# A change to a kernel

A Trainium2 kernel in raw Bass. Each change is traced through the code before it is run; then its result is given, and at the end why.

## The inputs

From the reference program:

~~~python
D_MODEL = 1024
BATCH = 1
SEQ = 256
DEPTH = 2
N_MEM = 256
MLA_HEADS = 4
MLA_Q_RANK = 256
MLA_KV_RANK = 128
MLA_NOPE_DIM = 64
MLA_ROPE_DIM = 32
MLA_V_DIM = 64
FOX_HEADS = 6
FOX_HEAD_DIM = 64
FOX_GATE_BIAS_MEAN = 3.0
DIL_HEADS = 6
DIL_HEAD_DIM = 64
DILATED_PAIRS = ((128, 1), (512, 4), (2048, 16))
D_MIX = MLA_HEADS * MLA_V_DIM + FOX_HEADS * FOX_HEAD_DIM + DIL_HEADS * DIL_HEAD_DIM
IN_SPLITS = (MLA_Q_RANK, MLA_KV_RANK, MLA_ROPE_DIM,
             3 * FOX_HEADS * FOX_HEAD_DIM, FOX_HEADS,
             3 * DIL_HEADS * DIL_HEAD_DIM)
IN_COLS = sum(IN_SPLITS)
XATTN_HEADS = 4
N_EXPERTS = 16
N_GROUPS = 4
EXPERTS_PER_GROUP = N_EXPERTS // N_GROUPS
TOP_K = 2
D_EXPERT = 256
ROPE_THETA = 10000.0
Q_BLOCK = 128
DIL_BLOCK = 64
NORM_EPS = 1e-5
NEG_INF = -1e30
DEEPNORM_ALPHA = (2 * DEPTH) ** 0.25
DEEPNORM_BETA = (8 * DEPTH) ** -0.25
kernel_name = "hybrid_mla_fox_dilated_moe_deepnorm"
~~~

The reference program's inputs, by name, type and shape:

~~~text
x: float32 [1, 256, 1024]
mem: float32 [1, 256, 1024]
positions: int32 [1, 256]
w_in: float32 [2, 1024, 2726]
b_forget: float32 [2, 6]
mla_q_gain: float32 [2, 256]
mla_kv_gain: float32 [2, 128]
mla_w_uq: float32 [2, 256, 384]
mla_w_ukv: float32 [2, 128, 512]
w_mix_out: float32 [2, 1024, 1024]
ln_mix_g: float32 [2, 1024]
ln_mix_b: float32 [2, 1024]
xattn_w_q: float32 [2, 1024, 1024]
xattn_w_kv: float32 [2, 1024, 2048]
xattn_w_o: float32 [2, 1024, 1024]
ln_mem_g: float32 [2, 1024]
ln_mem_b: float32 [2, 1024]
router_w: float32 [1024, 16]
router_bias: float32 [16]
expert_w_gate: float32 [2, 16, 1024, 256]
expert_w_up: float32 [2, 16, 1024, 256]
expert_w_down: float32 [2, 16, 256, 1024]
ln_ffn_g: float32 [2, 1024]
ln_ffn_b: float32 [2, 1024]
~~~

## The kernel

This version passes the check below. Parts that the changes do not touch are left out, as marked.

~~~python
from contextlib import ExitStack
import numpy as np
import concourse.bass as bass
from concourse import mybir
F32 = mybir.dt.float32
F32R = mybir.dt.float32r
I32 = mybir.dt.int32
ALU = mybir.AluOpType
ACT = mybir.ActivationFunctionType
AX = mybir.AxisListType.X
P = 128
MLA_H, FOX_H, DIL_H, X_H = 4, 6, 6, 4
HD = 64
ROPE = 32
MLA_D, FOX_D, DIL_D = 96, 66, 64
QR, KVR = 256, 128
NE, NG, EPG, DE = 16, 4, 4, 256
# ... lines 18 to 24 left out
    def __init__(self, sem, per, ahead=0):
        self.sem, self.per, self.ahead = sem, per, ahead
    def at(self, layer, count):
        return layer * self.per + (self.ahead + count)
# ... lines 29 to 36 stand in the diff
            subs += [(l, name, j) for j in js]
        for e in range(NE):
# ... lines 39 to 42 left out
def build(nc, x, mem, positions, w_in, b_forget, mla_q_gain, mla_kv_gain, mla_w_uq, mla_w_ukv, w_mix_out,
          ln_mix_g, ln_mix_b, xattn_w_q, xattn_w_kv, xattn_w_o, ln_mem_g, ln_mem_b, router_w, router_bias,
          expert_w_gate, expert_w_up, expert_w_down, ln_ffn_g, ln_ffn_b, out):
    _, T, DM = x.shape
    L = w_in.shape[0]
    TT = T // P
    KC = DM // P
    assert TT == 2 and KC == 8 and mem.shape[1] == T
    ALPHA = float((2 * L) ** 0.25)
    HEADS = MLA_H + FOX_H + DIL_H
# ... lines 53 to 74 stand in the diff
        landed_value.append(slot_total[i % RAW])
    def between(l, first, end):
        return range(index[l, *first], index[l, *end])
# ... lines 78 to 83 left out
    with ExitStack() as ctx:
        base = -(-nc.sbuf_base // 64) * 64
        place = [base]
        def sb(name, shape, dt=F32, at=None):
            size = int(np.prod(shape[1:])) * 4
            size = -(-size // 64) * 64
            if at is None:
                at = place[0]
                place[0] += size
            return nc.alloc_sbuf_tensor_at(name, shape, dt, offset=at), at + size
        raw, _ = sb("raw", [P, RAW, 1024])
        w_split, _ = sb("w_split", [P, 2, SPL, 1024], F32R)
        w_hi, w_lo = w_split[:, 0, :, :], w_split[:, 1, :, :]
        xs, _ = sb("xs", [P, TT, DM])
        xT_at = place[0]
        xT_hi, _ = sb("xT_hi", [P, KC, T], F32R)
        xT_lo, _ = sb("xT_lo", [P, KC, T], F32R)
        memT_hi, _ = sb("memT_hi", [P, KC, T], F32R)
        memT_lo, _ = sb("memT_lo", [P, KC, T], F32R)
        gb, _ = sb("gb", [P, 2, DM])
        ident, _ = sb("ident", [P, P])
        causal, _ = sb("causal", [P, 2 * P])
        dilmask, _ = sb("dilmask", [P, 2 * P])
        dilcount, _ = sb("dilcount", [P, 2 * P])
        upto, _ = sb("upto", [P, P], F32R)
        ones, _ = sb("ones", [P, P], F32R)
        cosb, _ = sb("cosb", [P, TT, 32])
        sinb, _ = sb("sinb", [P, TT, 32])
        gains, _ = sb("gains", [P, QR + KVR])
        bforget, _ = sb("bforget", [P, FOX_H])
        rbias, _ = sb("rbias", [P, NE])
        mhalf, _ = sb("mhalf", [P, 4])
        nmean, _ = sb("nmean", [P, 1])
        st, _ = sb("st", [P, 8, 4])
        mx, _ = sb("mx", [P, HEADS + X_H, TT])
        nmx, _ = sb("nmx", [P, HEADS + X_H, TT])
        sm, _ = sb("sm", [P, HEADS + X_H, TT])
        sm1, _ = sb("sm1", [P, HEADS, TT])
        ri, _ = sb("ri", [P, HEADS + X_H, TT])
        gates, _ = sb("gates", [P, TT, NE])
        earlier, _ = sb("earlier", [P, EPG, EPG])
        desc4, _ = sb("desc4", [P, TT * NG])
        iota, _ = sb("iota", [P, P])
        ing_r, _ = sb("ing", [P, TT * NG], F32R)
        ing = ing_r[:, :].bitcast(F32)
        g4, _ = sb("g4", [P, TT, EPG])
        posg, _ = sb("posg", [P, TT, NG])
        pos1, _ = sb("pos1", [P, TT])
        gs, _ = sb("gs", [P, NE])
        fl, _ = sb("fl", [P, 2 * NG + 2])
        flag, _ = sb("flag", [1, 2], I32)
        work = place[0]
        mixT_hi, _ = sb("mixT_hi", [P, KC, T], F32R)
        mixT_lo, _ = sb("mixT_lo", [P, KC, T], F32R)
        mq, _ = sb("mq", [P, TT, MLA_H, MLA_D])
        q_work = place[0]
        mk, _ = sb("mk", [P, TT, MLA_H, MLA_D])
        mv, _ = sb("mv", [P, TT, MLA_H, HD])
        fq, _ = sb("fq", [P, TT, FOX_H, FOX_D])
        fk, _ = sb("fk", [P, TT, FOX_H, FOX_D])
        fv, _ = sb("fv", [P, TT, FOX_H, HD])
        dq, _ = sb("dq", [P, TT, DIL_H, HD])
        dk, _ = sb("dk", [P, TT, DIL_H, HD])
        dv, _ = sb("dv", [P, TT, DIL_H, HD])
        kv_work = place[0]
        kTx, _ = sb("kTx", [P, KC, T])
        vx, _ = sb("vx", [P, TT, DM])
        head_work = place[0]
        qkT, _ = sb("qkT", [P, 2, 4 * P])
        p_sb, _ = sb("p_sb", [P, 2, 4 * P])
        pT, _ = sb("pT", [P, 2, 4 * P])
        used = place[0]
        junk, _ = sb("junk", [P, DM], at=head_work)
        lat, _ = sb("lat", [P, TT, QR + KVR], at=head_work)
        latT_hi, e2 = sb("latT_hi", [P, 3, T], F32R, at=kv_work)
        latT_lo, e3 = sb("latT_lo", [P, 3, T], F32R, at=e2)
        rot, e5 = sb("rot", [P, 2, 2, TT * DIL_H * 32], at=kv_work + 8192)
# ... lines 161 to 167 stand in the diff
        xg_lo, m2 = sb("xg_lo", [P, KC, NG, P], F32R, at=m0)
        y_hi, m3 = sb("y_hi", [P, NG, DM], F32R, at=m2)
        y_lo, m4 = sb("y_lo", [P, NG, DM], F32R, at=m3)
        sel, m5 = sb("sel", [P, TT, NG * P], F32R, at=m4)
# ... lines 172 to 177 stand in the diff
        xT_end = xT_at + 4 * 2 * KC * T
        selT, m1a = sb("selT", [P, NG, T], F32R, at=xT_at)
# ... lines 180 to 187 left out
        ov_y, o4 = sb("ov_y", [P, DM], at=o3)
        ov_sel, o5 = sb("ov_sel", [P, TT, P], at=m4)
        ov_selT, o6 = sb("ov_selT", [P, T], at=o5)
# ... lines 191 to 193 left out
        mem_tok, _ = sb("mem_tok", [P, TT, DM], at=work)
# ... lines 195 to 205 left out
        bank = [ctx.enter_context(nc.psum_tensor(f"bank{i}", [P, 512], F32)) for i in range(8)]
        B_QK, B_S, B_PT, B_O = bank[4], bank[5], bank[6], bank[7]
        def sem(name):
# ... lines 209 to 216 stand in the diff
        job = {name: n for n, (name, _, _, _) in enumerate(jobs)}
        pair = {name: k for name, _, _, k in jobs}
        held_by = {}
        for n, (name, _, _, k) in enumerate(jobs):
            held_by[name] = next((m for m, _, _, k_ in reversed(jobs[:n]) if k_ == k), None)
        evac_a = np.cumsum([a for _, a, _, _ in jobs]).tolist()
        evac_v = np.cumsum([v for _, _, v, _ in jobs]).tolist()
# ... lines 224 to 233 left out
        def banks(name):
            return [bank[2 * pair[name]], bank[2 * pair[name] + 1]]
# ... lines 236 to 239 left out
        turned = signal("turned", 7)
        job_a = signal("job_a", evac_a[-1])
        job_v = signal("job_v", evac_v[-1])
        x_ready = signal("x_ready", 6, 2)
        ln_nmean = signal("ln_nmean", 6)
        ln_sq = signal("ln_sq", 6)
        ln_rstd = signal("ln_rstd", 12)
        x_half = signal("x_half", 1)
# ... lines 248 to 253 stand in the diff
        qk_done = signal("qk_done", HEADS)
# ... lines 255 to 264 left out
        acc_read = signal("acc_read", 4)
        o_done = signal("o_done", HEADS + X_H)
# ... lines 267 to 273 stand in the diff
        route = signal("route", 29)
# ... lines 275 to 293 left out
        y_v = signal("y_v", 2 * NG)
        summed = signal("summed", 2)
# ... lines 296 to 298 left out
        ov_gathered = signal("ov_gathered", 1)
        ov_kept = signal("ov_kept", 5)
        ov_upped = signal("ov_upped", EPG)
        ov_silu = signal("ov_silu", EPG)
        ov_act = signal("ov_act", EPG)
        ov_turned = signal("ov_turned", EPG)
        ov_aT_in = signal("ov_aT_in", EPG)
        ov_used = signal("ov_used", EPG, 1)
# ... lines 307 to 324 left out
        out_sent = sem("out_sent")
        feat = lambda w: w.rearrange("(k p) n -> p k n", p=P)
# ... lines 327 to 333 stand in the diff
            for n in slots:
                turns[l].append(fill[k:k + n])
# ... lines 336 to 344 left out
        def _(sp):
            def tokens(t):
                sp.dma_start(xs[:, t, :], x[0][t * P:(t + 1) * P, :]).then_inc(x_in[t], 16)
            tokens(0)
            def load(i):
                sp.wait_ge(lo_ready, lo_at(i - RAW))
                for dst, src in pieces_of(i):
                    sp.dma_start(dst, src).then_inc(raw_in[i % RAW], 16)
            def pieces_of(i):
                l, name, j = stream[i]
                slot = i % RAW
                row = raw[:, slot, 0:width(i)]
                if name[1:].isdigit() and name[0] == "U":
                    r = raw[:, slot, :].rearrange("p (k g n) -> p k g n", k=2, g=2)
                    return [(r[:, :, g, :], feat(w[l][int(name[1:])])[:, 2 * j:2 * j + 2, :])
# ... lines 360 to 365 stand in the diff
                if name == "UQ":
                    return [(row.rearrange("p (k n) -> p k n", k=2), feat(mla_w_uq[l]))]
                if name == "UKV":
# ... lines 369 to 376 left out
            for i in range(len(stream)):
                load(i)
                if i == index[0, "A", 0]:
                    tokens(1)
                if i == index[0, "A", 3]:
# ... lines 382 to 390 stand in the diff
            act.wait_ge(split_free, free_at(i - SPL))
            nc.scalar.activation(w_hi[:, i % SPL, 0:w], raw[:, i % RAW, 0:w], ACT.Copy).then_inc(hi_ready, 1)
        def split_lo(dve, i):
            w = width(i)
            dve.wait_ge(hi_ready, hi_at(i))
            nc.vector.tensor_tensor(w_lo[:, i % SPL, 0:w], raw[:, i % RAW, 0:w],
                                    w_hi[:, i % SPL, 0:w].bitcast(F32), ALU.subtract).then_inc(lo_ready, 1)
# ... lines 398 to 402 left out
        def _(pool):
            nc.gpsimd.memset(ident[:, :], 0.0).then_inc(ident_in, 1)
# ... lines 405 to 461 left out
            def rotate(l, dst, src, n_heads, half, step, n0):
                shape = [P, TT, n_heads, half]
                c_ = cosb[:, :, 0:32:step].unsqueeze(2).to_broadcast(shape)
                s_ = sinb[:, :, 0:32:step].unsqueeze(2).to_broadcast(shape)
# ... lines 466 to 500 left out
                pool.wait_ge(job_a.sem, job_a.at(l, evac_a[job["A"]]))
# ... lines 502 to 511 left out
                pool.wait_ge(job_a.sem, job_a.at(l, evac_a[job["UQ"]]))
# ... lines 513 to 542 left out
        def _(act):
# ... lines 544 to 547 left out
            def turn_memory():
                for n in range(4):
                    act.wait_ge(mem_done, n + 1)
                    t, h = n // 2, n % 2
                    nc.scalar.activation(memT_hi[:, 4 * h:4 * h + 4, t * P:(t + 1) * P],
                                         bank[4 + n][:, :].rearrange("p (k m) -> p k m", k=4), ACT.Copy).then_inc(mem_a, 1)
            def wait_job(l, name):
                act.wait_ge(*job_done(l, name))
            def turn_x(l, name, t):
                wait_job(l, name)
# ... lines 558 to 563 stand in the diff
            def copy_job(l, name, dst, w):
                wait_job(l, name)
                for t, b in enumerate(banks(name)):
                    nc.scalar.activation(dst(t), w(b), ACT.Copy).then_inc(job_a.sem, 1)
            def heads_of(b, n, d):
                return b[:, 0:n * d].rearrange("p (h d) -> p h d", h=n)
            def evac_qk(l, h):
# ... lines 571 to 574 left out
                nc.scalar.activation(qkT[0:d, h % 2, :], B_QK[0:d, :], ACT.Copy).then_inc(qkT_ready.sem, 1)
            def exps(l, h):
# ... lines 577 to 579 left out
                for t in range(TT):
                    if h < HEADS:
                        sl = slice(0, P) if t == 0 else slice(P, 3 * P)
                        src, scale = p_sb[:, h % 2, sl], 1.0
                    else:
                        sl = slice(t * T, (t + 1) * T)
                        src, scale = score_bank(h)[:, sl], 1.0 / 16.0
# ... lines 587 to 589 left out
            def evac_o(l, h):
                if h < HEADS:
                    n = h // 2
                    act.wait_ge(o_done.sem, o_done.at(l, h + 1))
                    nc.scalar.activation(mixT_hi[:, n, :], B_O[:, 0:T], ACT.Copy).then_inc(o_hi.sem, 1)
# ... lines 595 to 600 left out
            def queries(l, name, c0):
                wait_job(l, name)
                for u, b in enumerate(banks(name)):
                    nc.scalar.activation(qTx[:, c0 + 2 * u:c0 + 2 * u + 2, :], b[:, :].rearrange("p (c t) -> p c t", c=2),
                                         ACT.Copy).then_inc(job_a.sem, 1)
            def square(l, n, t):
                k = 2 * n + t
# ... lines 608 to 614 stand in the diff
                nc.scalar.activation(silu[:, par, :], bank[par][:, 0:DE], ACT.Silu).then_inc(silu_ready.sem, 1)
            def aT_of(l, e, par):
                act.wait_ge(at_done.sem, at_done.at(l, e + 1))
                nc.scalar.activation(aT_hi[:, par, :, :], bank[2 + par][:, 0:2 * P].rearrange("p (c t) -> p c t", c=2),
                                     ACT.Copy).then_inc(aT_a.sem, 1)
            def y_of(l, g):
                act.wait_ge(split_free, free_at(index[l, f"D{EPG * g + EPG - 1}", 1]))
                for h in range(2):
                    nc.scalar.activation(y_hi[:, g, 512 * h:512 * h + 512], bank[4 + h][:, :], ACT.Copy).then_inc(y_a.sem, 1)
            def expert_turn(l, e, y=None):
# ... lines 625 to 631 left out
                split_hi(act, first + 4)
                aT_of(l, e, par)
# ... lines 634 to 645 stand in the diff
                if l == 0:
                    turn_memory()
                    sines()
                wait_job(l, "A")
                for t, b in enumerate(banks("A")):
# ... lines 651 to 664 stand in the diff
                for t, b in enumerate(banks("LT")):
                    nc.scalar.activation(latT_hi[:, :, t * P:(t + 1) * P],
                                         b[:, 0:3 * P].rearrange("p (k m) -> p k m", k=3), ACT.Copy).then_inc(job_a.sem, 1)
# ... lines 668 to 670 left out
                for i in range(first + 17, first + 19):
                    split_hi(act, i)
                nc.scalar.activation(st[:, 7, 1:2], mhalf[:, 0:1], ACT.Exp).then_inc(warmed, 1)
# ... lines 674 to 681 stand in the diff
                        copy_job(l, "DK", lambda t: dk[:, t, :, :], lambda b: heads_of(b, DIL_H, HD))
                    for nm, r in (("MK0", 0), ("MK1", 1)):
                        if index[l, nm, 3] in turns[l][s]:
                            wait_job(l, nm)
                            for u, b in enumerate(banks(nm)):
                                nc.scalar.activation(kTx[:, 4 * r + 2 * u:4 * r + 2 * u + 2, :],
                                                     b[:, :].rearrange("p (c t) -> p c t", c=2), ACT.Copy)\
                                    .then_inc(job_a.sem, 1)
# ... lines 690 to 749 left out
                for f in range(KC):
                    act.wait_ge(xg_done.sem, xg_done.at(l, f + 1))
                    for dst, b in zip((xg_hi, xg_lo), XG_APART.get(f, XG_BANKS[f:f + 1])):
                        nc.scalar.activation(dst[:, f, :, :].rearrange("p g s -> p (g s)"), bank[b][:, :],
                                             ACT.Copy).then_inc(xg_a.sem, 1)
# ... lines 755 to 759 left out
                for k in range(2):
                    nc.scalar.activation(selT[:, 2 * k:2 * k + 2, :], bank[6 + k][:, :].rearrange("p (g t) -> p g t", g=2),
                                         ACT.Copy).then_inc(selT_a.sem, 1)
# ... lines 763 to 765 left out
                for e in range(1, NE - 1):
                    expert_turn(l, e, e // EPG - 1 if e % EPG == 0 else None)
                silu_of(l, NE - 1, 1)
# ... lines 769 to 774 stand in the diff
                    with act.Fori(0, EPG) as e:
                        act.wait_ge(ov_upped.sem, ov_upped.at(l, e + 1))
# ... lines 777 to 782 left out
        def _(dve):
# ... lines 784 to 828 left out
            def wait_job(l, name):
                dve.wait_ge(*job_done(l, name))
            def turn_x(l, name, t):
                for h, b in enumerate(banks(name)):
                    dve.wait_ge(job_a.sem, job_a.at(l, evac_a[job[name]] - 1 + h))
                    hi = xT_hi[:, 4 * h:4 * h + 4, t * P:(t + 1) * P]
                    nc.vector.tensor_tensor(xT_lo[:, 4 * h:4 * h + 4, t * P:(t + 1) * P],
                                            b[:, :].rearrange("p (k m) -> p k m", k=4), hi.bitcast(F32), ALU.subtract)\
                        .then_inc(job_v.sem, 1)
            def copy_job(l, name, dst, w):
                wait_job(l, name)
                for t, b in enumerate(banks(name)):
                    nc.vector.tensor_copy(dst(t), w(b)).then_inc(job_v.sem, 1)
            def heads_of(b, n_, d):
                return b[:, 0:n_ * d].rearrange("p (h d) -> p h d", h=n_)
            def softmax_max(l, h):
                dve.wait_ge(s_done.sem, s_done.at(l, h + 1))
                if h < HEADS:
# ... lines 847 to 850 left out
                    scale = float(MLA_D if h < MLA_H else HD) ** -0.5
# ... lines 852 to 885 left out
            def evac_o(l, h):
                n_ = h // 2 if h < HEADS else h - HEADS // 2
                dve.wait_ge(o_hi.sem, o_hi.at(l, n_ + 1))
# ... lines 889 to 895 left out
            def add(l, n_, t, h, product, signal_):
                half = xs[:, t, 512 * h:512 * h + 512]
                nc.vector.scalar_tensor_tensor(half, half, ALPHA, product, ALU.mult, ALU.add,
                                               accum_out=st[:, 2 * n_ + t, 2 * h:2 * h + 1]).then_inc(signal_.sem, 1)
            def mean(l, n_, t):
# ... lines 901 to 906 stand in the diff
                    add(l, n_, t, 0, b[:, :], job_v)
            def add_tile(l, t):
                add(l, 1, t, 1, banks("XO1")[t][:, :], tile_added)
                dve.wait_ge(tile_added.sem, tile_added.at(l, t + 1))
                mean(l, 1, t)
            def add_second(l, n_, name):
                wait_job(l, name)
                for t, b in enumerate(banks(name)):
# ... lines 915 to 945 stand in the diff
                return v[:, 0:TT * NG]
            def by_tile(v, n_):
                return v[:, 0:TT * n_].rearrange("p (t n) -> p t n", t=TT)
# ... lines 949 to 1042 left out
            def further_tokens(l):
# ... lines 1044 to 1057 left out
                with dve.Fori(0, EPG) as e:
# ... lines 1059 to 1064 left out
                    dve.wait_ge(ov_used.sem, ov_used.at(l, e + 1))
                    dve.wait_ge(ov_y_in.sem, ov_y_in.at(l, e * 2 + 1))
                    for h in range(2):
                        c = slice(512 * h, 512 * h + 512)
                        nc.vector.tensor_tensor(ov_y[:, c], ov_y[:, c], bank[4 + h][:, :], ALU.add).then_inc(ov_y_in.sem, 1)
            def expert_turn(l, e, y=None):
# ... lines 1071 to 1077 left out
                split_lo(dve, first + 4)
                aT_of(l, e, par)
# ... lines 1080 to 1088 stand in the diff
                    split_lo(dve, first + 1)
                split_lo(dve, first + 2)
                split_lo(dve, first + 3)
# ... lines 1092 to 1099 left out
                dve.wait_ge(rms_step.sem, rms_step.at(l, 2))
                for t, b in enumerate(banks("A")):
# ... lines 1102 to 1120 stand in the diff
                    nc.vector.tensor_tensor(latT_lo[:, :, t * P:(t + 1) * P],
                                            b[:, 0:3 * P].rearrange("p (k m) -> p k m", k=3),
                                            latT_hi[:, :, t * P:(t + 1) * P].bitcast(F32), ALU.subtract)\
                        .then_inc(job_v.sem, 1)
                    f = b[:, 3 * P:3 * P + FOX_H].unsqueeze(2)
                    nc.vector.tensor_scalar(fq[:, t, :, HD:HD + 1], f, float(HD) ** 0.5, None, ALU.mult)\
                        .then_inc(job_v.sem, 1)
                    nc.vector.tensor_scalar(fk[:, t, :, HD + 1:HD + 2], f, -float(HD) ** 0.5, None, ALU.mult)\
                        .then_inc(job_v.sem, 1)
                for i in range(first + 14, first + 18):
                    split_lo(dve, i)
                wait_job(l, "UKV")
                for t, b in enumerate(banks("UKV")):
                    kv = b[:, :].rearrange("p (h d) -> p h d", h=MLA_H)
                    nc.vector.tensor_copy(mk[:, t, :, 0:HD], kv[:, :, 0:HD]).then_inc(job_v.sem, 1)
# ... lines 1136 to 1200 left out
                for j in range(2):
                    split_lo(dve, index[l, "RT", j])
                turn_x(l, "XT0c", 0)
# ... lines 1204 to 1213 stand in the diff
                router_groups(l)
# ... lines 1215 to 1239 left out
                for e in range(1, NE - 1):
                    expert_turn(l, e, e // EPG - 1 if e % EPG == 0 else None)
                act_of(l, NE - 1, 1)
# ... lines 1243 to 1248 stand in the diff
                    further_tokens(l)
# ... lines 1250 to 1258 stand in the diff
                pe.wait_ge(mem_in, 16)
# ... lines 1260 to 1267 left out
            pe.nop().then_inc(ov_used.sem, 1)
            pe.nop().then_inc(x_ready.sem, 2)
# ... lines 1270 to 1285 left out
            def rows(l, name, j, xhl, w, chunks=None, per=2):
# ... lines 1287 to 1297 left out
            def columns(l, name, j, xhl):
# ... lines 1299 to 1301 left out
                for k in range(2):
                    kc = 2 * j + k
                    r = tuple(v[:, kc, :] for v in xhl)
                    for cb in range(4):
                        lhs = tuple(v[:, k * 512 + cb * P:k * 512 + (cb + 1) * P] for v in parts)
                        ins = product(banks(name)[cb // 2][:, (cb % 2) * T:(cb % 2 + 1) * T], lhs, r,
                                      kc == 0 and cb % 2 == 0, kc == KC - 1 and cb % 2 == 1, shared=True)
                ins.then_inc(split_free, 1)
            xT, memT, mixT, latT = (xT_hi, xT_lo), (memT_hi, memT_lo), (mixT_hi, mixT_lo), (latT_hi, latT_lo)
# ... lines 1311 to 1317 stand in the diff
                    pe.wait_ge(o_lo.sem, o_lo.at(l, 2 * j + 2))
# ... lines 1319 to 1325 left out
            def turn_x(l, name, t, count):
                pe.wait_ge(x_ready.sem, x_ready.at(l, count))
                open_job(l, name)
                for f in range(KC):
                    ins = nc.tensor.transpose(banks(name)[f // 4][:, (f % 4) * P:(f % 4 + 1) * P],
                                              xs[:, t, f * P:(f + 1) * P], ident[:, :])
                ins.then_inc(turned.sem, 1)
            def keep_busy(n):
                for _ in range(n):
                    nc.tensor.matmul(bank[7][:, :], ones[:, :], memT_hi[:, 0:2, :].rearrange("p k t -> p (k t)"),
                                     start=True, stop=True)
# ... lines 1337 to 1507 left out
            def scatter(l, t, groups):
                for g in groups:
                    for h in range(2):
                        pe.wait_ge(y_v.sem, y_v.at(l, 2 * g + h + 1))
                        for v in (y_hi, y_lo):
# ... lines 1513 to 1521 stand in the diff
                    nc.tensor.transpose(bank[6][:, t * P:(t + 1) * P], ov_sel[:, t, :], ident[:, :])
                for t in range(TT):
                    nc.tensor.matmul(bank[7][:, 0:EPG], ov_sel[:, t, :], g4[:, t, :], start=t == 0, stop=t == 1)
# ... lines 1525 to 1529 left out
                ins.then_inc(ov_gathered.sem, 1)
                pe.wait_ge(ov_kept.sem, ov_kept.at(l, 5))
                pe.nop().then_inc(paused_t, 1)
                with pe.Fori(0, EPG) as e:
# ... lines 1534 to 1536 left out
                    ins.then_inc(ov_upped.sem, 1)
# ... lines 1538 to 1540 left out
                    ins.then_inc(ov_turned.sem, 1)
# ... lines 1542 to 1546 left out
                    ins.then_inc(ov_used.sem, 1)
                pe.wait_ge(ov_y_in.sem, ov_y_in.at(l, ov_y_in.per))
# ... lines 1549 to 1573 stand in the diff
                for i in range(first + 0, first + 2):
# ... lines 1575 to 1581 left out
                    gemm(i)
# ... lines 1583 to 1588 stand in the diff
                open_job(l, "LT")
# ... lines 1590 to 1597 stand in the diff
                        ins = nc.tensor.matmul(o, (ones if s < t else upto)[:, :].bitcast(F32), lf[:, s, :],
                                               start=s == 0, stop=s == t)
                ins.then_inc(turned.sem, 1)
# ... lines 1601 to 1693 left out
                ins.then_inc(turned.sem, 1)
                keep_busy(3)
                for h in range(2):
                    pe.wait_ge(job_v.sem, job_v.at(l, evac_v[job["XT1c"]] - 1 + h))
# ... lines 1698 to 1704 left out
                turn_a(l, NE - 1, 1)
# ... lines 1706 to 1720 stand in the diff
def kernel(**inputs):
# ... lines 1722 to 1733 left out
~~~

## The check

Each version is built for the chip and then run in the instruction-level simulator with its race detector on. The run must end, and the outputs must be finite and agree with the reference within bounds. A version can fail by a data race, a semaphore race, a deadlock, NaN or inf, wrong values, a read of memory that it has not written, or a refusal by the build. The simulator fills memory that was never written with NaN and refuses most reads of bytes that still belong to an earlier tile.

## Change 1, to the kernel above

~~~diff
--- before.py
+++ after.py
@@ -29,8 +29,8 @@
 def weight_stream(n_layers):
     subs = []
     for l in range(n_layers):
-        for name, js in (("A", range(4)), ("FV", range(4)), ("FK", range(4)), ("FQ", range(2)), ("UQ", range(1)),
-                         ("UKV", range(1)), ("FQ", range(2, 4)), ("DQ", range(4)), ("DK", range(4)), ("DV", range(4)),
+        for name, js in (("A", range(4)), ("FQ", range(4)), ("FK", range(4)), ("FV", range(2)), ("UQ", range(1)),
+                         ("UKV", range(1)), ("FV", range(2, 4)), ("DQ", range(4)), ("DK", range(4)), ("DV", range(4)),
                          ("MK0", range(4)), ("MK1", range(4)), ("MV0", range(4)), ("WO0", range(4)), ("WO1", range(4)),
                          ("MV1", range(4)), ("XQ0", range(4)), ("XQ1", range(4)), ("XO0", range(4)), ("XO1", range(4)),
                          ("RT", range(2)), ("U0", range(4))):
@@ -53,22 +53,24 @@
     c = 0
     cols = {}
     for name, width in (("CQ", QR), ("CKV", KVR), ("KR", ROPE), ("FQ", FOX_H * HD), ("FK", FOX_H * HD),
-                        ("FV", FOX_H * HD + FOX_H), ("DQ", DIL_H * HD), ("DK", DIL_H * HD),
+                        ("FV", FOX_H * HD), ("FF", FOX_H), ("DQ", DIL_H * HD), ("DK", DIL_H * HD),
                         ("DV", DIL_H * HD)):
         cols[name] = (c, width)
         c += width
     A_W = QR + KVR + ROPE
-    cols["A"] = (0, A_W)
+    A_ALL = A_W + FOX_H
     stream = weight_stream(L)
     index = {key: i for i, key in enumerate(stream)}
     def width(i):
         name = stream[i][1]
+        if name == "A":
+            return 2 * A_ALL
         if name in cols:
             return 2 * cols[name][1]
         return {"UQ": 768, "UKV": 512, "RT": 64}.get(name, 1024)
     def brings(i):
         name = stream[i][1]
-        return 32 if name[1:].isdigit() and name[0] == "U" else 16
+        return 32 if name == "A" or name[1:].isdigit() and name[0] == "U" else 16
     landed_value, slot_total = [], [0] * RAW
     for i in range(len(stream)):
         slot_total[i % RAW] += brings(i)
@@ -161,7 +163,7 @@
         assert e3 <= kv_work + 8192 and e5 <= head_work
         scaled, e6 = sb("scaled", [P, TT, DM], at=head_work + 4 * DM)
         assert e6 <= used
-        kf, _ = sb("kf", [P, TT, ROPE])
+        kf, _ = sb("kf", [P, TT, ROPE + FOX_H])
         fz, _ = sb("fz", [P, 4, TT * FOX_H])
         qTx, e4 = sb("qTx", [P, KC, T], at=q_work)
         xg_hi, m0 = sb("xg_hi", [P, KC, NG, P], F32R, at=work)
@@ -172,6 +174,9 @@
         assert m5 <= used
         rt, m6 = sb("rt", [P, 16, TT * NE], at=m2)
         assert m6 <= m3
+        junk_end, n1 = sb("junk_end", [P, DM], at=work)
+        scaled_end, n2 = sb("scaled_end", [P, TT, DM], at=n1)
+        assert n2 <= m2
         xs_hi, x1 = sb("xs_hi", [P, TT, DM], F32R, at=m3)
         xs_lo, x2 = sb("xs_lo", [P, TT, DM], F32R, at=x1)
         assert x2 <= m4
@@ -209,8 +214,8 @@
             return ctx.enter_context(nc.semaphore(name))
         def signal(name, per, ahead=0):
             return Signal(sem(name), per, ahead)
-        jobs = [("XT0", 2, 2, 0), ("XT1", 2, 2, 1), ("A", 6, 4, 0), ("FV", 2, 2, 1), ("FK", 0, 2, 0), ("LT", 2, 6, 1),
-                ("UQ", 2, 0, 2), ("UKV", 0, 4, 3), ("FQ", 2, 0, 0), ("DQ", 2, 0, 1), ("DK", 2, 0, 0), ("DV", 0, 2, 1),
+        jobs = [("XT0", 2, 2, 0), ("XT1", 2, 2, 1), ("A", 6, 4, 0), ("FQ", 2, 0, 1), ("FK", 0, 2, 0), ("LT", 2, 6, 1),
+                ("UQ", 2, 0, 2), ("UKV", 0, 4, 3), ("FV", 2, 0, 0), ("DQ", 2, 0, 1), ("DK", 2, 0, 0), ("DV", 0, 2, 1),
                 ("MK0", 2, 0, 0), ("MK1", 2, 0, 1), ("MV0", 0, 2, 0), ("WO0", 0, 2, 1), ("WO1", 0, 2, 0),
                 ("XT0b", 2, 2, 0), ("XT1b", 2, 2, 2), ("MV1", 0, 2, 1), ("XQ0", 2, 0, 0), ("XQ1", 2, 0, 1),
                 ("XO0", 0, 2, 0), ("XO1", 0, 0, 1), ("XT0c", 2, 2, 0), ("XT1c", 2, 2, 1), ("RT", 1, 0, 0)]
@@ -248,6 +253,8 @@
         tile_done = signal("tile_done", 1)
         tile_added = signal("tile_added", TT)
         half_turned = signal("half_turned", 1)
+        end_half = signal("end_half", 1)
+        begin_turned = sem("begin_turned")
         ln_scaled = signal("ln_scaled", 6)
         gb_in = signal("gb_in", 96)
         small_in = signal("small_in", 48)
@@ -267,7 +274,7 @@
         o_hi = signal("o_hi", HEADS // 2 + X_H)
         o_lo = signal("o_lo", HEADS // 2 + X_H)
         rms_step = signal("rms_step", 2)
-        fz_v = signal("fz_v", 2)
+        fz_v = signal("fz_v", 3)
         fz_a = signal("fz_a", 2)
         aug = signal("aug", 2)
         rope_step = signal("rope_step", 26)
@@ -327,7 +334,7 @@
         slots = [3] + [2] * 2 + [1] * 7 + [2] * 6 + [1] * 3
         turns, ahead_of = [], []
         for l in range(L):
-            fill = list(between(l, ("FQ", 2), ("WO0", 3)))
+            fill = list(between(l, ("FV", 2), ("WO0", 3)))
             assert sum(slots) == len(fill)
             k = 0
             turns.append([])
@@ -360,6 +367,11 @@
                             for g, w in enumerate((expert_w_gate, expert_w_up))]
                 if name[1:].isdigit() and name[0] == "D":
                     return [(raw[:, slot, :], expert_w_down[l][int(name[1:])][j * P:(j + 1) * P, :])]
+                if name == "A":
+                    r = row.rearrange("p (k n) -> p k n", k=2)
+                    w = feat(w_in[l])[:, 2 * j:2 * j + 2, :]
+                    f0 = cols["FF"][0]
+                    return [(r[:, :, 0:A_W], w[:, :, 0:A_W]), (r[:, :, A_W:A_ALL], w[:, :, f0:f0 + FOX_H])]
                 if name in cols:
                     c0, n = cols[name]
                     return [(row.rearrange("p (k n) -> p k n", k=2), feat(w_in[l])[:, 2 * j:2 * j + 2, c0:c0 + n])]
@@ -382,9 +394,13 @@
                     sp.dma_start(pos_i[:, :], positions[0].rearrange("(t p) -> p t", p=P),
                                  allow_slow_non_contiguous=True).then_inc(pos_in, 16)
                     sp.dma_start(mem_tok[:, :, :], mem[0].rearrange("(t p) d -> p t d", p=P)).then_inc(mem_in, 16)
+            sp.wait_ge(x_ready.sem, x_ready.at(L - 1, 5))
+            sp.dma_start(out[0][0:P, :], xs[:, 0, :]).then_inc(out_sent, 16)
+            sp.wait_ge(end_half.sem, end_half.at(L - 1, 1))
+            sp.dma_start(out[0][P:2 * P, 0:DM // 2], xs[:, 1, 0:DM // 2]).then_inc(out_sent, 16)
             sp.wait_ge(x_ready.sem, x_ready.at(L - 1, 6))
-            sp.dma_start(out[0].rearrange("(t p) d -> p t d", p=P), xs[:, :, :]).then_inc(out_sent, 16)
-            sp.wait_ge(out_sent, 16)
+            sp.dma_start(out[0][P:2 * P, DM // 2:DM], xs[:, 1, DM // 2:DM]).then_inc(out_sent, 16)
+            sp.wait_ge(out_sent, 48)
         def split_hi(act, i):
             w = width(i)
             act.wait_ge(raw_in[i % RAW], landed_value[i])
@@ -558,6 +574,14 @@
                 for h, b in enumerate(banks(name)):
                     nc.scalar.activation(xT_hi[:, 4 * h:4 * h + 4, t * P:(t + 1) * P],
                                          b[:, :].rearrange("p (k m) -> p k m", k=4), ACT.Copy).then_inc(job_a.sem, 1)
+            def turn_later(l):
+                for h, b in enumerate(banks("XT1")):
+                    if h == 0:
+                        act.wait_ge(begin_turned, l)
+                    else:
+                        wait_job(l, "XT1")
+                    nc.scalar.activation(xT_hi[:, 4 * h:4 * h + 4, P:2 * P],
+                                         b[:, :].rearrange("p (k m) -> p k m", k=4), ACT.Copy).then_inc(job_a.sem, 1)
             def keep_tokens(l, t):
                 act.wait_ge(x_ready.sem, x_ready.at(l, TT + t + 1))
                 nc.scalar.activation(xs_hi[:, t, :], xs[:, t, :], ACT.Copy).then_inc(xs_a.sem, 1)
@@ -608,7 +632,7 @@
                 act.wait_ge(ln_nmean.sem, ln_nmean.at(l, k + 1))
                 if k:
                     act.wait_ge(ln_sq.sem, ln_sq.at(l, k))
-                nc.scalar.activation(junk[:, :], xs[:, t, :], ACT.Square, bias=st[:, k, 1:2],
+                nc.scalar.activation((junk_end if n == 2 else junk)[:, :], xs[:, t, :], ACT.Square, bias=st[:, k, 1:2],
                                      accum_out=st[:, k, 2:3]).then_inc(ln_sq.sem, 1)
             def silu_of(l, e, par):
                 act.wait_ge(split_free, free_at(index[l, f"U{e}", 3]))
@@ -634,12 +658,13 @@
                 split_hi(act, first + 5)
             for l in range(L):
                 first = index[l, "A", 0]
-                split_hi(act, first)
+                if l == 0:
+                    split_hi(act, first)
+                turn_x(l, "XT0", 0)
                 if l:
-                    split_hi(act, first + 1)
-                turn_x(l, "XT0", 0)
-                turn_x(l, "XT1", 1)
-                if l == 0:
+                    turn_later(l)
+                else:
+                    turn_x(l, "XT1", 1)
                     split_hi(act, first + 1)
                 for i in range(first + 2, first + 8):
                     split_hi(act, i)
@@ -651,14 +676,16 @@
                     for g, (c0, n) in enumerate(((0, QR), (QR, KVR))):
                         nc.scalar.activation(junk[:, t * 512 + c0:t * 512 + c0 + n], b[:, c0:c0 + n], ACT.Square,
                                              scale=float(n) ** -0.5, accum_out=sm1[:, g, t:t + 1]).then_inc(job_a.sem, 1)
-                    nc.scalar.activation(kf[:, t, :], b[:, QR + KVR:A_W], ACT.Copy).then_inc(job_a.sem, 1)
-                for i in range(first + 8, first + 12):
+                    nc.scalar.activation(kf[:, t, :], b[:, QR + KVR:A_ALL], ACT.Copy).then_inc(job_a.sem, 1)
+                for i in range(first + 8, first + 10):
                     split_hi(act, i)
-                copy_job(l, "FV", lambda t: fv[:, t, :, 0:HD], lambda b: heads_of(b, FOX_H, HD))
-                act.wait_ge(fz_v.sem, fz_v.at(l, 1))
+                act.wait_ge(fz_v.sem, fz_v.at(l, 2))
                 nc.scalar.activation(fz[:, 2, :], fz[:, 1, :], ACT.Exp, scale=-1.0).then_inc(fz_a.sem, 1)
                 act.wait_ge(fz_a.sem, fz_a.at(l, 1))
                 nc.scalar.activation(fz[:, 3, :], fz[:, 2, :], ACT.Ln, bias=1.0).then_inc(fz_a.sem, 1)
+                for i in range(first + 10, first + 12):
+                    split_hi(act, i)
+                copy_job(l, "FQ", lambda t: fq[:, t, :, 0:HD], lambda b: heads_of(b, FOX_H, HD))
                 for i in range(first + 12, first + 14):
                     split_hi(act, i)
                 wait_job(l, "LT")
@@ -674,8 +701,8 @@
                 for s in range(HEADS + 3):
                     for i in ahead_of[l][s]:
                         split_hi(act, i)
-                    if index[l, "FQ", 3] in turns[l][s]:
-                        copy_job(l, "FQ", lambda t: fq[:, t, :, 0:HD], lambda b: heads_of(b, FOX_H, HD))
+                    if index[l, "FV", 3] in turns[l][s]:
+                        copy_job(l, "FV", lambda t: fv[:, t, :, :], lambda b: heads_of(b, FOX_H, HD))
                     if index[l, "DQ", 3] in turns[l][s]:
                         copy_job(l, "DQ", lambda t: dq[:, t, :, :], lambda b: heads_of(b, DIL_H, HD))
                     if index[l, "DK", 3] in turns[l][s]:
@@ -769,6 +796,9 @@
                 for j in range(2):
                     split_hi(act, index[l, f"D{NE - 1}", j])
                 aT_of(l, NE - 1, 1)
+                if l + 1 < L:
+                    for j in range(2):
+                        split_hi(act, index[l + 1, "A", j])
                 y_of(l, NG - 1)
                 over = overflow(act, l, paused_a)
                 with act.If(over > 0):
@@ -901,6 +931,8 @@
                 k = 2 * n_ + t
                 nc.vector.tensor_scalar(st[:, k, 1:2], st[:, k, 0:1], st[:, k, 2:3], -1.0 / DM, ALU.add, ALU.mult)\
                     .then_inc(ln_nmean.sem, 1)
+            def scaled_of(n_):
+                return scaled_end if n_ == 2 else scaled
             def add_first(l, n_, name):
                 wait_job(l, name)
                 for t, b in enumerate(banks(name)):
@@ -915,31 +947,32 @@
                     add(l, n_, t, 1, b[:, :], job_v)
                     dve.wait_ge(job_v.sem, job_v.at(l, evac_v[job[name]] - 1 + t))
                     mean(l, n_, t)
-            def add_experts(l):
-                dve.wait_ge(summed.sem, summed.at(l, 2))
-                for t in range(TT):
-                    for h in range(2):
-                        add(l, 2, t, h, bank[2 * t + h][:, :], acc_read)
-                    dve.wait_ge(acc_read.sem, acc_read.at(l, 2 * t + 2))
-                    mean(l, 2, t)
+            def add_experts(l, t):
+                dve.wait_ge(summed.sem, summed.at(l, t + 1))
+                for h in range(2):
+                    add(l, 2, t, h, bank[2 * t + h][:, :], acc_read)
+                dve.wait_ge(acc_read.sem, acc_read.at(l, 2 * t + 2))
+                mean(l, 2, t)
             def scale(l, n_, t):
                 k = 2 * n_ + t
                 dve.wait_ge(gb_in.sem, gb_in.at(l, 32 * (n_ + 1)))
                 dve.wait_ge(ln_nmean.sem, ln_nmean.at(l, k + 1))
-                nc.vector.scalar_tensor_tensor(scaled[:, t, :], xs[:, t, :], st[:, k, 1:2], gb[:, 0, :],
+                nc.vector.scalar_tensor_tensor(scaled_of(n_)[:, t, :], xs[:, t, :], st[:, k, 1:2], gb[:, 0, :],
                                                ALU.add, ALU.mult).then_inc(ln_scaled.sem, 1)
             def norm_part(l, n_, t, c, signal_):
                 k = 2 * n_ + t
-                nc.vector.scalar_tensor_tensor(xs[:, t, c], scaled[:, t, c], st[:, k, 3:4], gb[:, 1, c],
+                nc.vector.scalar_tensor_tensor(xs[:, t, c], scaled_of(n_)[:, t, c], st[:, k, 3:4], gb[:, 1, c],
                                                ALU.mult, ALU.add).then_inc(signal_.sem, 1)
-            def norm_x(l, n_, t):
+            def factors(l, n_, t):
                 dve.wait_ge(ln_scaled.sem, ln_scaled.at(l, 2 * n_ + t + 1))
                 dve.wait_ge(ln_rstd.sem, ln_rstd.at(l, 2 * (2 * n_ + t) + 2))
+            def norm_x(l, n_, t):
+                factors(l, n_, t)
                 norm_part(l, n_, t, slice(0, DM), x_ready)
-            def rest_of_norm(l, n_):
-                norm_x(l, n_, 0)
-                scale(l, n_, 1)
-                norm_x(l, n_, 1)
+            def norm_halves(l, n_, t, first):
+                factors(l, n_, t)
+                norm_part(l, n_, t, slice(0, DM // 2), first)
+                norm_part(l, n_, t, slice(DM // 2, DM), x_ready)
             R = [rt[:, i, :] for i in range(16)]
             q = [0]
             def G4(v):
@@ -1080,9 +1113,8 @@
                 split_lo(dve, first + 5)
             for l in range(L):
                 first = index[l, "A", 0]
-                split_lo(dve, first)
-                if l:
-                    split_lo(dve, first + 1)
+                if l == 0:
+                    split_lo(dve, first)
                 turn_x(l, "XT0", 0)
                 turn_x(l, "XT1", 1)
                 if l == 0:
@@ -1102,19 +1134,18 @@
                     for g_, (c0, w) in enumerate(((0, QR), (QR, KVR))):
                         nc.vector.scalar_tensor_tensor(lat[:, t, c0:c0 + w], b[:, c0:c0 + w], sm1[:, 2 + g_, t:t + 1],
                                                        gains[:, c0:c0 + w], ALU.mult, ALU.mult).then_inc(job_v.sem, 1)
-                for i in range(first + 8, first + 12):
+                z3 = lambda i: fz[:, i, :].rearrange("p (t f) -> p t f", t=TT)
+                nc.vector.tensor_tensor(z3(0), kf[:, :, ROPE:], bforget[:, :].unsqueeze(1).to_broadcast([P, TT, FOX_H]),
+                                        ALU.add).then_inc(fz_v.sem, 1)
+                dve.wait_ge(fz_v.sem, fz_v.at(l, 1))
+                nc.vector.scalar_tensor_tensor(fz[:, 1, :], fz[:, 0, :], -1.0, fz[:, 0, :], ALU.mult, ALU.max).then_inc(fz_v.sem, 1)
+                for i in range(first + 8, first + 10):
                     split_lo(dve, i)
-                for t, b in enumerate(banks("FV")):
-                    dve.wait_ge(job_a.sem, job_a.at(l, evac_a[job["FV"]] - 1 + t))
-                    nc.vector.tensor_tensor(fz[:, 0, t * FOX_H:(t + 1) * FOX_H], b[:, FOX_H * HD:FOX_H * HD + FOX_H],
-                                            bforget[:, :], ALU.add).then_inc(job_v.sem, 1)
-                dve.wait_ge(job_v.sem, job_v.at(l, evac_v[job["FV"]]))
-                nc.vector.scalar_tensor_tensor(fz[:, 1, :], fz[:, 0, :], -1.0, fz[:, 0, :], ALU.mult, ALU.max).then_inc(fz_v.sem, 1)
-                split_lo(dve, first + 12)
                 dve.wait_ge(fz_a.sem, fz_a.at(l, 2))
                 nc.vector.scalar_tensor_tensor(fz[:, 1, :], fz[:, 0, :], 0.0, fz[:, 3, :], ALU.min, ALU.subtract)\
                     .then_inc(fz_v.sem, 1)
-                split_lo(dve, first + 13)
+                for i in range(first + 10, first + 14):
+                    split_lo(dve, i)
                 copy_job(l, "FK", lambda t: fk[:, t, :, 0:HD], lambda b: heads_of(b, FOX_H, HD))
                 for t, b in enumerate(banks("LT")):
                     dve.wait_ge(job_a.sem, job_a.at(l, evac_a[job["LT"]] - 1 + t))
@@ -1204,10 +1235,7 @@
                 wait_job(l, "XO1")
                 add_tile(l, 1)
                 scale(l, 1, 1)
-                dve.wait_ge(ln_scaled.sem, ln_scaled.at(l, 4))
-                dve.wait_ge(ln_rstd.sem, ln_rstd.at(l, 8))
-                norm_part(l, 1, 1, slice(0, DM // 2), x_half)
-                norm_part(l, 1, 1, slice(DM // 2, DM), x_ready)
+                norm_halves(l, 1, 1, x_half)
                 turn_x(l, "XT1c", 1)
                 u = index[l, "U0", 0]
                 split_lo(dve, u)
@@ -1243,6 +1271,9 @@
                 split_lo(dve, index[l, f"D{NE - 1}", 0])
                 aT_of(l, NE - 1, 1)
                 split_lo(dve, index[l, f"D{NE - 1}", 1])
+                if l + 1 < L:
+                    for j in range(2):
+                        split_lo(dve, index[l + 1, "A", j])
                 y_of(l, NG - 1)
                 over = overflow(dve, l, paused_v)
                 with dve.If(over > 0):
@@ -1250,9 +1281,12 @@
                 with dve.If(over < 1):
                     for s_ in (ov_picked, ov_kept, ov_act, ov_aT_in, ov_y_in):
                         dve.nop().then_inc(s_.sem, s_.per)
-                add_experts(l)
+                add_experts(l, 0)
                 scale(l, 2, 0)
-                rest_of_norm(l, 2)
+                add_experts(l, 1)
+                norm_x(l, 2, 0)
+                scale(l, 2, 1)
+                norm_halves(l, 2, 1, end_half)
         @block.tensor
         def _(pe):
             def turn_memory():
@@ -1311,7 +1345,7 @@
             KINDS = {"MK0": (columns, memT), "MK1": (columns, memT), "XQ0": (columns, xT), "XQ1": (columns, xT),
                      "MV0": (rows, memT, 512), "MV1": (rows, memT, 512), "WO0": (rows, mixT, 512),
                      "WO1": (rows, mixT, 512), "XO0": (rows, mixT, 512), "XO1": (rows, mixT, 512),
-                     "A": (rows, xT, A_W)}
+                     "A": (rows, xT, A_ALL)}
             def gemm(i):
                 l, name, j = stream[i]
                 if name == "WO0":
@@ -1513,9 +1547,10 @@
                             ins = nc.tensor.matmul(bank[2 * t + h][:, :], selT[:, g, t * P:(t + 1) * P],
                                                    v[:, g, 512 * h:512 * h + 512], start=g == 0 and v is y_hi,
                                                    stop=g == NG - 1 and v is y_lo, skip_group_check=True)
-                if t == TT - 1 and g == NG - 1:
+                if g == NG - 1:
                     ins.then_inc(summed.sem, 1)
             def further_tokens(l):
+                pe.wait_ge(y_v.sem, y_v.at(l, 2 * NG))
                 pe.wait_ge(ov_picked.sem, ov_picked.at(l, 1 + TT))
                 pe.nop().then_inc(paused_t, 1)
                 for t in range(TT):
@@ -1549,25 +1584,31 @@
                 pe.nop().then_inc(paused_t, 1)
                 for t in range(TT):
                     for h in range(2):
-                        ins = nc.tensor.matmul(bank[2 * t + h][:, :], ov_selT[:, t * P:(t + 1) * P],
-                                         ov_y[:, 512 * h:512 * h + 512], start=False, stop=True, skip_group_check=True)
-                ins.then_inc(summed.sem, 1)
+                        nc.tensor.matmul(bank[2 * t + h][:, :], ov_selT[:, t * P:(t + 1) * P],
+                                         ov_y[:, 512 * h:512 * h + 512], start=False, stop=False, skip_group_check=True)
             for l in range(L):
                 first = index[l, "A", 0]
                 if l:
-                    keep_busy(27)
+                    keep_busy(20)
                 if l == 0:
                     warm(12)
                     pe.wait_ge(x_in[0], 16)
                 turn_x(l, "XT0", 0, -1)
                 if l:
-                    keep_busy(3)
+                    keep_busy(5)
+                    pe.wait_ge(end_half.sem, end_half.at(l - 1, 1))
+                    for f in range(KC):
+                        if f == KC // 2:
+                            pe.wait_ge(x_ready.sem, x_ready.at(l, 0))
+                        ins = nc.tensor.transpose(banks("XT1")[f // 4][:, (f % 4) * P:(f % 4 + 1) * P],
+                                                  xs[:, 1, f * P:(f + 1) * P], ident[:, :])
+                        if f == KC // 2 - 1:
+                            ins.then_inc(begin_turned, 1)
+                    ins.then_inc(turned.sem, 1)
+                    keep_busy(11)
                 else:
                     pe.wait_ge(x_in[1], 16)
-                turn_x(l, "XT1", 1, 0)
-                if l:
-                    keep_busy(11)
-                else:
+                    turn_x(l, "XT1", 1, 0)
                     warm(8)
                 ready(l, "XT0")
                 pe.wait_ge(job_v.sem, job_v.at(l, evac_v[job["XT1"]] - 1))
@@ -1583,6 +1624,8 @@
                 if l == 0:
                     pe.wait_ge(fp_tables, 3)
                     pe.wait_ge(mem_v, 4)
+                pe.wait_ge(job_v.sem, job_v.at(l, evac_v[job["A"]]))
+                pe.wait_ge(fz_v.sem, fz_v.at(l, 3))
                 open_job(l, "FK")
                 for i in range(first + 8, first + 12):
                     gemm(i)
@@ -1590,8 +1633,6 @@
                 for t, b in enumerate(banks("LT")):
                     for k in range(3):
                         nc.tensor.transpose(b[:, k * P:(k + 1) * P], lat[:, t, k * P:(k + 1) * P], ident[:, :])
-                    if t == 0:
-                        pe.wait_ge(fz_v.sem, fz_v.at(l, 2))
                     o = b[:, 3 * P:3 * P + FOX_H]
                     lf = fz[:, 1, :].rearrange("p (t f) -> p t f", t=TT)
                     for s in range(t + 1):
@@ -1706,15 +1747,15 @@
                 pe.wait_ge(selT_a.sem, selT_a.at(l, 2))
                 scatter(l, 0, range(NG - 1))
                 experts_down(l, NE - 1)
-                scatter(l, 1, range(NG - 1))
-                scatter(l, 0, [NG - 1])
-                scatter(l, 1, [NG - 1])
+                scatter(l, 1, range(2))
                 over = overflow(pe, l, paused_t)
                 with pe.If(over > 0):
                     further_tokens(l)
                 with pe.If(over < 1):
-                    for s_, n in ((ov_gathered, 1), (ov_upped, EPG), (ov_turned, EPG), (ov_used, EPG), (summed, 1)):
+                    for s_, n in ((ov_gathered, 1), (ov_upped, EPG), (ov_turned, EPG), (ov_used, EPG)):
                         pe.nop().then_inc(s_.sem, n)
+                scatter(l, 0, [NG - 1])
+                scatter(l, 1, range(2, NG))
 _INS = ["x", "mem", "positions", "w_in", "b_forget", "mla_q_gain", "mla_kv_gain", "mla_w_uq", "mla_w_ukv",
         "w_mix_out", "ln_mix_g", "ln_mix_b", "xattn_w_q", "xattn_w_kv", "xattn_w_o", "ln_mem_g", "ln_mem_b",
         "router_w", "router_bias", "expert_w_gate", "expert_w_up", "expert_w_down", "ln_ffn_g", "ln_ffn_b"]
~~~

### Trace

1. Inventory, in the diff's order.
   - Stream: FQ moves before FK; FV is cut 2+2 around UQ and UKV.
   - Columns: six forget-gate columns `FF` leave FV and join A (A_ALL = 422); A brings 32.
   - SBUF: `kf` widens to 38; `junk_end` and `scaled_end` are placed at `work`.
   - Jobs: FQ (2,0) on pair 1, FV (2,0) on pair 0.
   - Semaphores: `end_half` and `begin_turned` are new; `fz_v` counts 3.
   - SP: two DMAs per A piece, three output DMAs, a final wait for 48.
   - ACT: `turn_later`, `junk_end`, A0/A1 splits moved to the previous layer's end, the fz work moved.
   - DVE: `add_experts` per tile, `norm_halves`, fz from `kf`, the same split move.
   - PE: XT1 in halves, `fz_v` awaited before FK, scatters around the overflow branch, `summed` from scatter only.

2. Columns of A. c runs 256, 384, 416, then FQ 416, FK 800, FV 1184, FF 1568. IN_SPLITS gives 416 + 1152 = 1568 for the gate, so it matches. Width is 2*422 = 844, below 1024. A matmul output is 422 fp32, below 512. Both DMA pieces fill `r[:, :, 0:416]` and `[416:422]`. `brings` gives 32 and `load` increments 16 per piece, so `landed_value` agrees.

3. Job counters. ACT increments in the order XT0 2, XT1 2, A 6, FQ 2, LT 2, UQ 2, FV 2. DVE's order is XT 2+2, A 4, FK 2, LT 6, UKV 4; the two removed `fz` increments match FV's v going to 0. Both follow the jobs list.

4. Does DVE read `kf` before ACT's second copy? `z3(0)` reads both tiles, and the visible waits just before it are for `rms_step` only. The rms steps themselves are in lines left out. However, the preceding `lat` instructions read both A banks, and ACT's last access to each bank is the `kf` copy. The Trainium skill (PSUM page) says ScalarE and VectorE reads of one bank and quadrant collide, so the working order already places those reads after all six ACT evacuations. The same engine's `z3(0)` inherits it. The removed fz lines held no wait for `bforget`, so its wait lies earlier too.

5. The fz chain. z → 1; DVE waits 1; abs → 2; ACT waits 2, then Exp, Ln → `fz_a` 2; DVE waits `fz_a` 2; the final write → 3; PE waits 3. Layer 1 shifts by `per` = 3. Could PE's wait before FK deadlock? DVE needs split_lo(first+8, +9) first, and ACT makes those highs before its fz wait. Their slots come from pieces up to first+9-SPL, at most first+7 for two or more slots; those gemms precede the wait. No cycle appears.

6. Is `fv` ready for the forget heads? FV is now copied late. fill[0:3] = FV2, FV3, DQ0, so ACT copies FV at s=0. s=1 takes DQ1 and DQ2; s=2 takes DQ3 and DK0. DK is on pair 0, held by FV, so opening it makes PE wait for FV's evacuation. Fox heads start at h=4, later than that. The reader is therefore ordered.

7. Early A splits. ACT order: D15 0 and 1, aT_of, A0, A1, y_of(3). DVE: D15 0, aT_of, D15 1, A0, A1, y_of(3). `experts_down(15)` needs D15 and aT only, both issued earlier. Layer 1 drops both splits on both engines; layer 0 keeps A0 before XT0 and A1 after XT1. Each piece is split once, in stream order.

8. Tail buffers. `junk_end` is 4 KiB and `scaled_end` 8 KiB, inside 32 KiB of `xg_hi`/`xg_lo`. PE's last read of xg is U15, before `summed`. DVE waits `summed` 1 before writing; ACT's Square waits `ln_nmean`, which follows that. The next layer's mixT writes come after many chained waits.

9. `summed`. scatter(0, range(3)) ends at g=2, no increment; scatter(1, range(2)) none; scatter(0,[3]) gives 1; scatter(1, range(2,4)) gives 2. `summed` per layer is 2 and the else branch's increment is gone. After 1, DVE reads banks 0 and 1 while PE writes 2 and 3: different banks. Starts at g=0 happened for both tiles before the branch, so `start=False` accumulates properly. The new `y_v` 8 wait guards banks 4 and 5 for the overflow path. `selT` and y are now read after that path; overlap with the overflow buffers lies in left-out lines.

10. DVE tail: add 0, scale 0 (ln_scaled 5), add 1 (waits acc_read 4), norm 0 (x_ready fifth), scale 1, halves (`end_half`, x_ready sixth). From DVE, ACT's squares need only means 5 and 6. No ring of waits forms.

11. XT1 without `open_job`. For l=1 PE has passed x_ready.at(1,-1) = 7, after acc_read 4, so banks 2 and 3 are free. end_half.at(0,1) = 1; f=0..3 read columns 0..511; f=4 waits x_ready 8; `begin_turned` becomes 1 at f=3 and ACT waits 1. ACT reads bank 2 while PE writes bank 3. DVE follows `job_a`.

12. Output. x_ready 13 guards tile 0, end_half 2 the first half, x_ready 14 the rest. The three destinations are disjoint and 3*16 = 48 is awaited.

13. `kf` has 38 columns for the pool's rotation, whose slicing is in left-out lines; no printed line shows a misread. No printed line still calls `rest_of_norm`.

14. Weighing: no printed step gives a fault. The riskiest new access is `z3(0)` reading `kf`, closed by the bank ordering of step 4; next is late `fv`, closed by DK's opening on pair 0. Residual risk lies in the overflow branch and the hidden `kf` slices. The forecast is a pass.

Verdict before the run: it passes the check (chance of passing: 77 in 100).

### Result

The version passed the check. It also gave the right result on a Trainium2 chip.

## Why change 1 passed

A near version failed with a data race:

~~~text
RaceCondition: Single-core race (core 0)
WRITE(scaled_108) without proper synchronization with prior op READ(y_lo_115) which is PE instruction #2096, but this WRITE is only synchronized with PE instructions through #2088.
Prior Instruction I-7810 :  PE Matmult out=[dt.float32@bank3_set:[[512, 128], [1, 512]]] in=[dt.float32r@y_lo_115_set+3584:[[4096, 128], [1, 512]], dt.float32r@selT_120_set+896:[[1024, 128], [1, 128]]] start_tensor_calc=False stop_tensor_calc=True tile_size=(128, 128) tile_position=(0, 0)  update:S[summed]++1
[cut]
~~~

From that version to this one:

~~~diff
--- before.py
+++ after.py
@@ -175,4 +175,7 @@
         rt, m6 = sb("rt", [P, 16, TT * NE], at=m2)
         assert m6 <= m3
+        junk_end, n1 = sb("junk_end", [P, DM], at=work)
+        scaled_end, n2 = sb("scaled_end", [P, TT, DM], at=n1)
+        assert n2 <= m2
         xs_hi, x1 = sb("xs_hi", [P, TT, DM], F32R, at=m3)
         xs_lo, x2 = sb("xs_lo", [P, TT, DM], F32R, at=x1)
@@ -630,5 +633,5 @@
                 if k:
                     act.wait_ge(ln_sq.sem, ln_sq.at(l, k))
-                nc.scalar.activation(junk[:, :], xs[:, t, :], ACT.Square, bias=st[:, k, 1:2],
+                nc.scalar.activation((junk_end if n == 2 else junk)[:, :], xs[:, t, :], ACT.Square, bias=st[:, k, 1:2],
                                      accum_out=st[:, k, 2:3]).then_inc(ln_sq.sem, 1)
             def silu_of(l, e, par):
@@ -929,4 +932,6 @@
                 nc.vector.tensor_scalar(st[:, k, 1:2], st[:, k, 0:1], st[:, k, 2:3], -1.0 / DM, ALU.add, ALU.mult)\
                     .then_inc(ln_nmean.sem, 1)
+            def scaled_of(n_):
+                return scaled_end if n_ == 2 else scaled
             def add_first(l, n_, name):
                 wait_job(l, name)
@@ -953,9 +958,9 @@
                 dve.wait_ge(gb_in.sem, gb_in.at(l, 32 * (n_ + 1)))
                 dve.wait_ge(ln_nmean.sem, ln_nmean.at(l, k + 1))
-                nc.vector.scalar_tensor_tensor(scaled[:, t, :], xs[:, t, :], st[:, k, 1:2], gb[:, 0, :],
+                nc.vector.scalar_tensor_tensor(scaled_of(n_)[:, t, :], xs[:, t, :], st[:, k, 1:2], gb[:, 0, :],
                                                ALU.add, ALU.mult).then_inc(ln_scaled.sem, 1)
             def norm_part(l, n_, t, c, signal_):
                 k = 2 * n_ + t
-                nc.vector.scalar_tensor_tensor(xs[:, t, c], scaled[:, t, c], st[:, k, 3:4], gb[:, 1, c],
+                nc.vector.scalar_tensor_tensor(xs[:, t, c], scaled_of(n_)[:, t, c], st[:, k, 3:4], gb[:, 1, c],
                                                ALU.mult, ALU.add).then_inc(signal_.sem, 1)
             def factors(l, n_, t):
~~~

The riskiest point is the early start of the closing norm. `summed` now rises after tile 0's last scatter, and DVE runs `scale(l, 2, 0)` while PE still executes `scatter(l, 1, range(2, NG))`, which reads `y_hi`, `y_lo` and `selT`.

The old `scaled` lies at `head_work + 4 * DM`. From the printed shapes that is bytes 63744 to 71936 after `work`, while `y_lo` covers 49152 to 65536. They share 1792 bytes, in group 3 of `y_lo`. The message names this pair: WRITE(scaled) against PE #2096, the read at `y_lo` +3584, synchronized only through #2088. The gap of 8 equals the eight matmuls of two groups, two halves and `y_hi`/`y_lo`. `junk`, at 59648 to 63744, lies wholly in `y_lo` as well; the printed part of the message, which is cut, does not name that pair.

`scaled_end` and `junk_end` occupy 12288 bytes from `work`, inside the 16384 of `xg_hi`, whose expert reads precede `summed`. Deciding rule, from message and code: a semaphore count orders a write only after the reads issued before that increment, so a buffer written then must avoid everything PE reads later without first waiting for the writer. In the starting kernel DVE waited for `summed` 2, which needed the increment on the last scatter's last matmul, after all scatters, as well as the one from the overflow branch; that protected the old placement.

The trace in hindsight. The forecast was right. Step 8 decided it: the new buffers sit in `xg_hi`, and PE's reads of that region come before `summed`. It did not say that the old places overlap `y_lo`, and step 14 named the `kf` read as riskiest instead. Step 4 inferred the order of the `kf` copies from the bank rule because lines are left out; steps 8 and 9 also leaned on unprinted lines for U15 and the overflow buffers. The pass settles the wider `kf` in the rotation and the late `fv` for these inputs; whether the overflow branch ran is not shown.

To carry over. When a semaphore is made to fire per tile so that a consumer starts sooner, compute the byte ranges of every buffer the consumer then writes against everything the producer still reads for the later tile.
